# A change to a kernel

A Trainium2 kernel in Tile. Each change is traced through the code before it is run; then its result is given, and at the end why.

## The inputs

From the reference program:

~~~python
D_MODEL = 1024
BATCH = 1
SEQ = 4096
DEPTH = 1
DEC_BATCH = 1
DEC_SEQ = 64
PAST_LEN = 1024
CHUNK = 64
D_MIX = 2 * D_MODEL
D_A = D_MIX // 2
GMLP_HEADS = 8
GMLP_HEAD_DIM = D_A // GMLP_HEADS
GMLP_CHUNK = 128
D_B = D_MIX - D_A
SSM_HEAD_DIM = 64
SSM_HEADS = D_B // SSM_HEAD_DIM
SSM_GROUPS = 2
SSM_STATE = 128
GN = SSM_GROUPS * SSM_STATE
CONV_W = 4
CONV_DIM = D_B + 2 * GN
SSD_CHUNK = CHUNK
D_IN_PROJ = 3 * D_A + D_B + CONV_DIM + SSM_HEADS
SPLITS = (D_A, 2 * D_A, 3 * D_A, 3 * D_A + D_B, 3 * D_A + D_B + CONV_DIM)
EPS = 1e-5
kernel_name = "hybrid_gmlp_ssd_streaming_step"
_first_inputs = setup_inputs
_narrow_inputs = setup_inputs
~~~

The reference program's inputs, by name, type and shape:

~~~text
x_prompt: float32 [1, 4096, 1024]
x_sample: float32 [1, 64, 1024]
state_ssm: float32 [1, 1, 16, 64, 128]
state_conv: float32 [1, 1, 3, 1536]
norm_in_w: float32 [1, 1024]
w_in: float32 [1, 1024, 5648]
gmlp_ln_w: float32 [1, 1024]
gmlp_ln_b: float32 [1, 1024]
gmlp_ws: float32 [1, 8, 128, 128]
gmlp_bs: float32 [1, 8, 128]
conv_w: float32 [1, 4, 1536]
conv_b: float32 [1, 1536]
dt_bias: float32 [1, 16]
a_log: float32 [1, 16]
d_skip: float32 [1, 16]
ssm_norm_w: float32 [1, 1024]
w_out: float32 [1, 2048, 1024]
norm_f_w: float32 [1024]
~~~

## The kernel

This version passes the check below. Parts that the changes do not touch are left out, as marked.

~~~python
from contextlib import ExitStack
import concourse.bass as bass
import concourse.tile as tile
from concourse import mybir
from concourse.masks import make_identity
from concourse._compat import with_exitstack
F32 = mybir.dt.float32
F32R = mybir.dt.float32r
AF = mybir.ActivationFunctionType
ALU = mybir.AluOpType
PSUM = bass.MemoryType.PSUM
DRAM = bass.MemoryType.DRAM
P = 128
EPS = 1e-5
ADD, SUB = ALU.add, ALU.subtract
# ... lines 16 to 19 left out
HEADS = 16
HD = 64
GROUPS = 2
NST = 128
CONV = DB + 2 * GROUPS * NST
CT = CONV // P
# ... lines 26 to 28 left out
SB = 6
# ... lines 30 to 37 left out
def bc(ap, axis, shape):
    return ap.unsqueeze(axis).to_broadcast(shape)
# ... lines 40 to 68 left out
):
# ... lines 70 to 82 left out
    keep = ctx.enter_context(tc.tile_pool(name="keep", bufs=1))
    dram = ctx.enter_context(tc.tile_pool(name="dram", bufs=1, space=DRAM))
    ab, where = [], {}
    for bi, chunks in enumerate(blocks):
        n = chunks[-1][0] + chunks[-1][1]
        ab.append(dram.tile([2 * D, n], F32, tag=f"ab{bi}", name=f"ab{bi}"))
        for off, L, gc, smp in chunks:
            where[gc] = (bi, off)
    ident = keep.tile([P, P], F32, tag="ident", name="ident")
    make_identity(nc, ident)
# ... lines 93 to 97 left out
    NPR = 8 + 8 + 4 * CT + CT + 8 + 8
    prm = keep.tile([P, NPR], F32, tag="prm", name="prm")
    LNW, LNB, CW, CB, SNW, DSK = 0, 8, 16, 16 + 4 * CT, 16 + 5 * CT, 24 + 5 * CT
    def rsqrt_mean(out, ss, scale):
        dve.tensor_scalar(out, ss, scale, EPS, ALU.mult, ALU.add)
        pool.tensor_tensor(out, out, mhalf[: out.shape[0]].to_broadcast(list(out.shape)), ALU.pow)
    late = []
    def phase1(p2):
# ... lines 106 to 119 left out
        wk = right(est, "wk", 2)
# ... lines 121 to 134 left out
        dtb = cst.tile([P, HEADS], F32, tag="dtb", name="dtb")
        ab_ = cst.tile([P, HEADS], F32, tag="ab_", name="ab_")
# ... lines 137 to 149 left out
        def save_conv(nm, dst, tag="x"):
            row = wk.tile([P, P], F32, tag=tag, name="crow", padded_shape=[P, D], bufs=4)
            t = wk.tile([P, 3, CT], F32, tag="cvo", name="cvo", bufs=1)
            dve.tensor_copy(t, carry[nm].rearrange("p c k -> p k c"))
            pt = psf()
            pe.transpose(pt[: 3 * CT, :P], t.rearrange("p k c -> p (k c)"), ident)
# ... lines 156 to 158 left out
        def save_state(dst):
            t = wk.tile([P, 8, P], F32, tag="x", name="sto", bufs=4)
            for q in range(2):
                pt = ps4()
                for i in range(4):
                    j = 4 * q + i
                    pe.transpose(
                        pt[:, i, :], S[:, j // 4, 2 * (j % 4) : 2 * (j % 4) + 2, :].rearrange("p h d -> p (h d)"), ident
# ... lines 167 to 171 left out
        def fetch_state(src):
            t = wk.tile([P, 8, P], F32, tag="x", name="sti", bufs=4)
            sp.dma_start(t, src[0, 0].rearrange("h p n -> (h p) n").rearrange("(j q) n -> q j n", q=P))
            return t
        def set_state(t):
            for q in range(2):
                pt = ps4()
                for i in range(4):
                    pe.transpose(pt[:, i, :], t[:, 4 * q + i, :], ident)
# ... lines 181 to 206 left out
        class Operands:
# ... lines 208 to 220 left out
            def fetch(self, n=99):
                while self.cols and n:
# ... lines 223 to 232 left out
                    if u[0] == "v":
                        if spare:
                            t = wk.tile([P, 4 * WGD], F32, tag="acb", name="wa12")
# ... lines 236 to 251 left out
                    if spare:
                        raw[n1] = wk.tile([P, h], F32, tag="ea", name="wa11")
                        raw[n2] = wk.tile([P, h], F32, tag="xdt", name="wa12")
# ... lines 255 to 339 left out
        def halves(chunks):
            return [(off, L, gc, smp) for off, L, gc, smp in chunks]
        def xrows(chunks, kh, T, tag="acb"):
# ... lines 343 to 346 left out
            def load(ci):
                off, L, gc, smp = chunks[ci]
                t = wk.tile([P, D], F32, tag=tag, name="xt", padded_shape=[P, 4 * WGD])
# ... lines 350 to 354 left out
            def norm(ci):
                off, L, gc, smp = chunks[ci]
                t = held[ci]
                if kh == 0:
                    sq = wk.tile([P, D], mybir.dt.bfloat16, tag="xh", name="sqj", bufs=1)
                    ss = wk.tile([P, 1], F32, tag="ss1", name="ss1", bufs=4)
                    act.activation(sq[:L], t[:L], AF.Square, accum_out=ss[:L])
                    rsqrt_mean(rsx[:L, ci : ci + 1], ss[:L], 1.0 / D)
                dve.tensor_scalar(t[:L, : D // 2], t[:L, : D // 2], rsx[:L, ci : ci + 1], None, ALU.mult)
            def turn(ci):
                off, L, gc, smp = chunks[ci]
                t = held.pop(ci)
                pt = ps4()
                for i in range(4):
                    pe.transpose(pt[:, i, :L], t[:L, i * P : (i + 1) * P], ident[:L, :L])
                for i in range(4):
                    k = 4 * kh + i
                    act.activation(xq[:, k, off : off + L], pt[:, i, :L], AF.Copy, scale=nwt[:, k : k + 1])
# ... lines 373 to 381 left out
        def right_operands(start=False):
# ... lines 383 to 385 left out
            sl = [slice(2 * i, 2 * i + 2) for i in range(2)]
# ... lines 387 to 415 left out
        def last_operands():
            T = sum(c[1] for c in blocks[-1])
# ... lines 418 to 424 left out
            return [lambda i=i: split(slice(2 * i, 2 * i + 2)) for i in range(4)]
# ... lines 426 to 458 left out
        def rows0_norm(ci):
            t = rows0[ci]
            sq = wk.tile([P, D], mybir.dt.bfloat16, tag="xh", name="sqj", bufs=1)
            ss = wk.tile([P, 1], F32, tag="ss1", name="ss1", bufs=4)
            act.activation(sq, t, AF.Square, accum_out=ss)
            rsqrt_mean(rsx[:, ci : ci + 1], ss, 1.0 / D)
            dve.tensor_scalar(t, t, rsx[:, ci : ci + 1], None, ALU.mult)
        def rows0_turn(ci, kh):
            t, xq = rows0[ci], xq_view(TS)
            pt = ps4()
            for i in range(4):
                k = 4 * kh + i
                pe.transpose(pt[:, i, :], t[:, k * P : (k + 1) * P], ident)
            for i in range(4):
                k = 4 * kh + i
                o = xq[:, k, ci * P : (ci + 1) * P]
                if kh:
                    dve.tensor_scalar(o, pt[:, i, :], nwt[:, k : k + 1], None, ALU.mult)
                else:
                    act.activation(o, pt[:, i, :], AF.Copy, scale=nwt[:, k : k + 1])
# ... lines 479 to 495 left out
            sp.dma_start(ab_, a_log[0].partition_broadcast(P))
            sp.dma_start(
                crow[: 3 * CT, :], state_conv[0, 0].rearrange("k c -> (k c)").rearrange("(r q) -> r q", q=P)
            )
            for hq in range(2):
                sp.dma_start(wsl[hq], gmlp_ws[0, 4 * hq : 4 * hq + 4].rearrange("h t s -> t h s"))
                sp.dma_start(
                    bsb[hq], gmlp_bs[0, 4 * hq : 4 * hq + 4].rearrange("h t -> (h t)").partition_broadcast(P)
                )
        def vectors():
            dve.tensor_copy(drow, bc(dsm, 2, [8, 2, HD]))
            pt = psf()
            pe.transpose(pt[:, :DSK], prow[:DSK, :], ident[:DSK, :DSK])
            pe.transpose(pt[:, DSK:NPR], drow.rearrange("j t q -> j (t q)"), ident[:8, :8])
            dve.tensor_copy(prm, pt[:, :NPR])
            act.activation(ab_, ab_, AF.Exp)
            dve.tensor_scalar(ab_, ab_, -1.0, None, ALU.mult)
            pt = psf()
            pe.transpose(pt[:, : 3 * CT], crow[: 3 * CT, :], ident[: 3 * CT, : 3 * CT])
            dve.tensor_copy(
                carry["s"].rearrange("p c k -> p k c"), pt[:, : 3 * CT].rearrange("p (k c) -> p k c", k=3)
            )
        def mixing_weights(hq):
            dve.memset(wsl[hq][0:64, :, 64:P], 0.0)
            pt = ps4()
            for i in range(4):
                pe.transpose(pt[:, i, :], wsl[hq][:, i, :], ident)
            dve.tensor_copy(wst[:, 4 * hq : 4 * hq + 4, :], pt)
        def mixing_bias(hq):
            pt = ps4()
            pe.matmul(pt, ones, wst[:, 4 * hq : 4 * hq + 4, :], start=True, stop=True)
            for i in range(4):
                h = 4 * hq + i
                dve.scalar_tensor_tensor(
                    bT[:, h, :], pt[:, i, :], prm[:, LNB + h : LNB + h + 1], bsb[hq][:, i * P : (i + 1) * P],
                    ALU.mult, ALU.add,
                )
        for ci in range(3):
            rows0_load(ci)
        ops.fetch(1)
        for ci in range(3, SB):
            rows0_load(ci)
        ops.fetch()
        parameters()
        dve.memset(carry["p"], 0.0)
        dve.memset(S, 0.0)
        ro = right_operands(True)
        for ci in range(3):
            rows0_norm(ci)
        ops.ahead(1)
        for ci in range(3):
            rows0_turn(ci, 0)
        run(ro[1])
        for ci in range(3):
            rows0_turn(ci, 1)
        ops.ahead()
        run(ro[2])
        turns0 = [[lambda ci=ci, kh=kh: rows0_turn(ci, kh) for kh in range(2)] for ci in range(SB)]
        hooks = {
            0: ([lambda ci=ci: rows0_norm(ci) for ci in (3, 4, 5)] + turns0[3], turns0[4]),
            1: (turns0[5] + ro["T1"] + ro["T2"] + ro["T4"] + ro[4], []),
            2: (ro[6] + ro["T3"], []),
            3: (ro[7], []),
            4: (ro[5], []),
            5: (ro[3], []),
        }
        pend = []
        class Block:
            def __init__(self, bi):
                self.bi, self.chunks = bi, blocks[bi]
                self.C = len(self.chunks)
                self.T = self.chunks[-1][0] + self.chunks[-1][1]
                self.full = [c for c in self.chunks if c[1] == P]
# ... lines 569 to 575 stand in the diff
                off, L, gc, smp = self.chunks[ci]
                mv = wk.tile([P, 2], F32, tag="mv", name="mv")
                dve.bn_aggr(mv[:L], self.bst[:L, ci].rearrange("p a b -> p (a b)"))
                rs = wk.tile([P, 1], F32, tag="rs1", name="rs1", bufs=4)
                rsqrt_mean(rs[:L], mv[:L, 1:2], 1.0)
                dve.tensor_scalar(rows, rows, mv[:L, 0:1], rs[:L, 0:1], ALU.subtract, ALU.mult)
            def mix(self, h):
                full = len(self.full)
                cgroups = [list(range(i, min(i + 4, full))) for i in range(0, full, 4)]
                if full < self.C:
                    cgroups.append([self.C - 1])
                V = self.V(h)
                for cg in cgroups:
                    L = self.chunks[cg[0]][1]
                    n = len(cg)
                    pt = ps4()
                    for i, ci in enumerate(cg):
                        pe.matmul(pt[:, i, :L], V[:L, ci, :], wst[:L, h, :L], start=True, stop=True)
                    dve.scalar_tensor_tensor(
                        V[:, cg[0] : cg[0] + n, :L],
                        pt[:, :n, :L],
                        prm[:, LNW + h : LNW + h + 1],
                        bc(bT[:, h, :L], 1, [P, n, L]),
                        ALU.mult,
                        ALU.add,
                    )
            def decay(self):
                C, dtr, chunks = self.C, self.dtr, self.chunks
                CH = C * HEADS
                f = lambda t: t[:, :C].rearrange("p c h -> p (c h)")
                t0, t1, t2 = (
                    wk.tile([P, SB, HEADS], F32, tag=("cbm", "bth", "btl")[i], name=f"sp{i}", bufs=1)
                    for i in range(3)
                )
                x_, a_, b_, c_ = f(dtr), f(t0), f(t1), f(t2)
                def one():
                    dve.scalar_tensor_tensor(a_, x_, -1.0, x_, ALU.mult, ALU.min)
                    act.activation(a_, a_, AF.Exp)
                def two():
                    dve.tensor_scalar(b_, a_, 2.0, None, ALU.add)
                    dve.reciprocal(b_, b_)
                    dve.tensor_tensor(a_, a_, b_, ALU.mult)
                    dve.tensor_tensor(b_, a_, a_, ALU.mult)
                    dve.tensor_scalar(c_, b_, 1.0 / 15, 1.0 / 13, ALU.mult, ALU.add)
                def three():
                    for m in (11, 9, 7, 5, 3, 1):
                        dve.tensor_tensor(c_, c_, b_, ALU.mult)
                        dve.tensor_scalar(c_, c_, 1.0 / m, None, ALU.add)
                def four():
                    dve.tensor_tensor(c_, c_, a_, ALU.mult)
                    dve.tensor_scalar(c_, c_, 2.0, None, ALU.mult)
                    dve.scalar_tensor_tensor(x_, x_, 0.0, c_, ALU.max, ALU.add)
                    dve.tensor_tensor(t0[:, :C], dtr[:, :C], bc(ab_, 1, [P, C, HEADS]), ALU.mult)
                    if chunks[-1][3] and chunks[-1][1] < P:
                        dve.memset(t0[chunks[-1][1] :, C - 1, :], 0.0)
# ... lines 631 to 642 stand in the diff
                acb = wk.tile([P, 8, P], F32, tag="acb", name="acb")
                r0 = ci * HEADS + 8 * gi
                sp.dma_start(
                    acb.rearrange("p h t -> p (h t)"),
                    self.acd[r0 : r0 + 8, :].rearrange("h t -> (h t)").partition_broadcast(P),
                )
                self.sh[ci, gi] = {"acb": acb}
            def ssd_shared(self, ci):
                off, L, gc, smp = self.chunks[ci]
                cs = slice(off, off + L)
                xb = self.xb
                pcb = ps4()
                for gi in range(GROUPS):
                    pe.matmul(pcb[:L, gi, :L], xb(8 + gi)[:, cs], xb(10 + gi)[:, cs], start=True, stop=True)
                    pe.transpose(pcb[:L, 2 + gi, :], xb(8 + gi)[:, cs], ident)
                self.sh[ci] = {"pcb": pcb}
            def ssd_shared2(self, ci):
                off, L, gc, smp = self.chunks[ci]
                s = self.sh[ci]
                pcb = s.pop("pcb")
                cbm = wk.tile([P, GROUPS, P], F32, tag="cbm", name="cbm", bufs=1)
                dve.tensor_tensor(cbm[:L, :, :L], pcb[:L, 0:2, :L], bc(triu[:L, :L], 1, [L, 2, L]), ALU.mult)
                bth = wk.tile([P, GROUPS, P], F32R, tag="bth", name="bth", bufs=1)
                btl = wk.tile([P, GROUPS, P], F32R, tag="btl", name="btl", bufs=1)
                act.copy(bth[:L], pcb[:L, 2:4, :])
                dve.tensor_tensor(btl[:L], pcb[:L, 2:4, :], bth[:L].bitcast(F32), ALU.subtract)
                s["cbm"], s["bt"] = cbm, (bth, btl)
            def ssd_decay(self, ci, gi):
# ... lines 671 to 679 stand in the diff
                for e in range(2):
                    act.activation(
                        ea[64 * e : 64 * e + 64, :, :L],
                        acb[64 * e : 64 * e + 64, :, :L].rearrange("p (j e) t -> p j e t", e=2)[:, :, e, :],
                        AF.Exp,
                    )
                s["dte"], s["ea"] = dte, ea
            def ssd_m(self, ci, gi):
                off, L, gc, smp = self.chunks[ci]
# ... lines 689 to 702 stand in the diff
                px = ps4()
                for i in range(4):
                    pe.transpose(px[:L, i, :], self.xb(4 * gi + i)[:, cs], ident)
# ... lines 706 to 711 stand in the diff
                xdt = wk.tile([P, 8, HD], F32, tag="xdt", name="xdt")
                dve.tensor_tensor(
                    xdt[:L],
                    px[:L].rearrange("p a (b c) -> p (a b) c", b=2),
                    bc(self.dtr[:L, ci, h0 : h0 + 8], 2, [L, 8, HD]),
# ... lines 717 to 722 stand in the diff
                s = self.sh[ci, gi]
                M, xdt = s["acb"], s["xdt"]
                py = ps4()
                for i in range(8):
                    e = i % 2
                    pe.matmul(py[64 * e : 64 * e + 64, i // 2, :L], xdt[:L, i, :], M[:L, i, :L], start=True, stop=True)
                po = ps4()
                for j in range(4):
                    pe.matmul(
                        po[:, j, :L],
                        S[:, gi, 2 * j : 2 * j + 2, :].rearrange("p h d -> p (h d)"),
                        self.xb(10 + gi)[:, cs],
                        start=True,
                        stop=True,
                    )
                s["py"], s["po"] = py, po
            def ssd_xd(self, ci, gi):
                off, L, gc, smp = self.chunks[ci]
                s = self.sh[ci, gi]
                xdt, dte = s["xdt"], s["dte"]
                dve.tensor_tensor(xdt[:L], xdt[:L], bc(dte[:L, 0, :], 2, [L, 8, HD]), ALU.mult)
                xh = wk.tile([P, 8, HD], F32R, tag="xh", name="xh", bufs=1)
                act.copy(xh[:L], xdt[:L])
                s["xh"] = xh
            def ssd_y2(self, ci, gi):
                off, L, gc, smp = self.chunks[ci]
                s = self.sh[ci, gi]
                ea = s["ea"]
                dve.tensor_tensor(ea[:, :, :L], s.pop("po")[:, :, :L], ea[:, :, :L], ALU.mult)
                dve.tensor_tensor(ea[:, :, :L], s.pop("py")[:, :, :L], ea[:, :, :L], ALU.add)
            def ssd_xl(self, ci, gi):
                off, L, gc, smp = self.chunks[ci]
                s = self.sh[ci, gi]
# ... lines 756 to 769 stand in the diff
                bth, btl = self.sh[ci]["bt"]
                pst = pss.tile([P, 8, HD], F32, tag="ss", name="pst")
                pe.matmul(pst, bth[:L, gi, :], s["xh"][:L], start=True, stop=False)
                pe.matmul(pst, bth[:L, gi, :], s["xl"][:L], start=False, stop=False)
                pe.matmul(pst, btl[:L, gi, :], s["xh"][:L], start=False, stop=True)
                s["pst"] = pst
            def ssd_state2(self, ci, gi):
                s = self.sh.pop((ci, gi))
                dve.tensor_tensor(S[:, gi], S[:, gi], bc(s["dte"][:, 1, :], 2, [P, 8, HD]), ALU.mult)
                dve.tensor_tensor(S[:, gi], S[:, gi], s["pst"], ALU.add)
            def ssd_steps(self, before=None, after=None):
                us = [(ci, gi) for ci in range(self.C) for gi in range(GROUPS)]
                out = []
                add = lambda f, *a: out.append(lambda: f(*a))
                add(self.ssd_fetch, *us[0])
                add(self.ssd_shared, 0)
                add(self.ssd_fetch, *us[1])
                add(self.ssd_decay, *us[0])
                add(self.ssd_m, *us[0])
                add(self.ssd_x, *us[0])
                add(self.ssd_shared2, 0)
                add(self.ssd_xdt, *us[0])
                add(self.ssd_m2, *us[0])
                for i, u in enumerate(us):
                    nx = us[i + 1] if i + 1 < len(us) else None
                    if before:
                        out += before(*u)
                    add(self.ssd_y, *u)
                    if nx:
                        add(self.ssd_decay, *nx)
                    add(self.ssd_xd, *u)
                    if nx:
                        add(self.ssd_m, *nx)
                    add(self.ssd_xl, *u)
                    add(self.ssd_y2, *u)
# ... lines 805 to 812 stand in the diff
                        add(self.ssd_xdt, *nx)
                    add(self.ssd_state2, *u)
                    if nx:
                        if nx[1] == 0:
                            add(self.ssd_shared2, nx[0])
                        add(self.ssd_m2, *nx)
                        if i + 2 < len(us):
                            add(self.ssd_fetch, *us[i + 2])
                    if after:
                        out += after(*u)
                return out
            def sumsq(self, ssum):
                chunks, full = self.chunks, self.full
                def f(pt):
                    for ci, (off, L, gc, smp) in enumerate(chunks):
                        pe.matmul(pt[:L, ci : ci + 1], ssum[:, off : off + L], ones[:, 0:1], start=True, stop=True)
                    n, g0 = len(full), full[0][2]
                    rsqrt_mean(rsb[:, g0 : g0 + n], pt[:, :n], 1.0 / DB)
                    for ci in range(n, len(chunks)):
                        off, L, gc, smp = chunks[ci]
                        rsqrt_mean(rsb[:L, gc : gc + 1], pt[:L, ci : ci + 1], 1.0 / DB)
                return f
        class Strassen(Block):
            def __init__(self, bi):
                super().__init__(bi)
                self.BC = arena[:, : 4 * TS].rearrange("p (c t) -> p c t", c=4)
                self.X = arena[:, 4 * TS : CT * TS].rearrange("p (c t) -> p c t", c=8)
# ... lines 840 to 845 stand in the diff
                self.alloc(SB)
                V = self.Vt
                for vg in range(2):
                    gl, gr = 2 * vg, 2 * vg + 1
                    for iq, q in enumerate(ORDER):
                        hi, lo = ops.get(self.bi, ("v", vg), q)
                        thi, tlo = hop[q][:, 0], hop[q][:, 1]
                        pvs = []
                        for i in range(HC):
                            pv = pm()[:, :WGD]
                            for j in range(4):
                                a, b = thi[:, j, i * P : (i + 1) * P], tlo[:, j, i * P : (i + 1) * P]
                                pe.matmul(pv, a, hi[:, j, :], start=(j == 0), stop=False)
                                pe.matmul(pv, a, lo[:, j, :], start=False, stop=False)
                                pe.matmul(pv, b, hi[:, j, :], start=False, stop=(j == 3))
                            pvs.append(pv)
                        before, after = hooks.pop(7 * vg + iq, ([], [])) if self.bi == 0 else ([], [])
                        run(before)
                        ops.ahead()
                        fill.tick()
                        for i, pv in enumerate(pvs):
                            c11, c12 = V[:, i, gl], V[:, HC + i, gl]
                            c21, c22 = V[:, i, gr], V[:, HC + i, gr]
                            stat = lambda c, g: dve.bn_stats(self.bst[:, c, g, :], V[:, c, g, :WG])
                            self.add_up(q, pv, (c11, c12, c21, c22))
                            if q == 2:
                                stat(i, gl)
                            elif q == 7:
                                stat(i, gr)
                            elif q == 5:
                                stat(HC + i, gr)
                            elif q == 3:
                                stat(HC + i, gl)
                        run(after)
                        while pend and q == 7 and vg == 0:
                            pend.pop()(psf())
                dve.tensor_tensor(
                    self.dtr.rearrange("p c (g n) -> p c g n", g=4),
                    V[:, :, :, WG:],
                    bc(dtb.rearrange("p (g n) -> p g n", g=4), 1, [P, SB, 4, 4]),
                    ADD,
                )
            def products(self, u, place, hold=None):
                cs = [place(i, j) for i in (1, 2) for j in (1, 2)]
                for q in ORDER:
                    hi, lo = ops.get(self.bi, u, q)
                    thi, tlo = hop[q][:, 0], hop[q][:, 1]
                    b = pm()[:, :N2]
                    for j in range(4):
                        pe.matmul(b, hi[:, j, :], thi[:, j, :], start=j == 0, stop=False)
                        pe.matmul(b, hi[:, j, :], tlo[:, j, :], start=False, stop=False)
                        pe.matmul(b, lo[:, j, :], thi[:, j, :], start=False, stop=j == 3)
                    ops.ahead()
                    yield q
                    if len(cs[0].shape) == 3:
                        b = b.rearrange("p (c t) -> p c t", c=HC)
                    self.add_up(q, b, cs, hold)
            def add_up(self, q, b, cs, hold=None):
                c11, c12, c21, c22 = cs
                if q == 1:
                    act.copy(c12, b)
                elif q == 2:
                    dve.tensor_tensor(c11, b, c12, ADD)
                elif q == 4:
                    if hold is None:
                        act.copy(c21, b)
                    else:
                        hold.append(b)
                elif q == 6:
                    dve.tensor_tensor(c12, b, c12, ADD)
                elif q == 7:
                    dve.tensor_tensor(c22, b, c12, ADD)
# ... lines 918 to 926 left out
            def conv(self, i):
# ... lines 928 to 933 left out
                half = lambda j: slice(3 + (j - 1) * N2, 3 + j * N2)
                self.unit(("c", i), lambda a, j: raws[a - 1][:, half(j)])
                out = []
                for c, raw in zip(pair, raws):
                    o = self.xb(c)
                    cw = lambda k, c=c: prm[:, CW + k * CT + c : CW + k * CT + c + 1]
                    def one(o=o, raw=raw, cw=cw, c=c):
                        act.activation(
                            o, raw[:, 3 : 3 + TS], AF.Identity, bias=prm[:, CB + c : CB + c + 1], scale=cw(3)
                        )
                        dve.scalar_tensor_tensor(o, raw[:, 2 : 2 + TS], cw(2), o, ALU.mult, ALU.add)
                    def two(o=o, raw=raw, cw=cw):
                        dve.scalar_tensor_tensor(o, raw[:, 1 : 1 + TS], cw(1), o, ALU.mult, ALU.add)
                    def three(o=o, raw=raw, cw=cw, c=c):
                        dve.scalar_tensor_tensor(o, raw[:, 0:TS], cw(0), o, ALU.mult, ALU.add)
# ... lines 949 to 952 left out
            def u_unit(self, i):
                ts = [ring.tile([P, TS + 6], F32, tag="at", name="ut") for _ in range(2)]
                half = lambda j: slice((j - 1) * N2, j * N2)
                self.unit(("u", i), lambda a, j: ts[a - 1][:, half(j)])
                def mul(a):
                    t3 = ts[a][:, :TS].rearrange("p (c t) -> p c t", c=SB)
                    dve.tensor_tensor(self.V(2 * i + a), t3, self.V(2 * i + a), ALU.mult)
                return [lambda: mul(1), lambda: mul(0)]
            def g_unit(self, i):
                ts = [ring.tile([P, TS + 6], F32, tag="at", name="at") for _ in range(2)]
                half = lambda j: slice((j - 1) * N2, j * N2)
                self.unit(("g", i), lambda a, j: ts[a - 1][:, half(j)])
                out = []
                for a in range(2):
                    h = 2 * i + a
                    def gate(t=ts[a], h=h):
                        t3 = t[:, :TS].rearrange("p (c t) -> p c t", c=SB)
                        dve.tensor_tensor(t3, self.V(h), t3, ALU.mult)
# ... lines 971 to 978 left out
            def z_fin(self, t, acc):
                def one():
                    x3 = self.xb(t).rearrange("p (c t) -> p c t", c=SB)
                    dve.tensor_tensor(x3, x3, self.V(t), ALU.mult)
                    sp.dma_start(ab[self.bi][D + t * P : D + (t + 1) * P, :], self.xb(t))
# ... lines 984 to 991 left out
            def run(self):
                bi = self.bi
                if bi == 0:
                    fill.over(14)
                    fill.later += [lambda: None] * 7 + [vectors]
                    fill.later += [lambda f=f, hq=hq: f(hq) for f in (mixing_weights, mixing_bias) for hq in range(2)]
                self.v_stage()
                fill.flush()
                for ci in range(SB):
                    fill.later.append(
                        lambda ci=ci: self.layer_norm(ci, self.Vt[:, ci, :, :WG])
                    )
                dec = self.decay()
                fill.later += dec[:2]
                fill.later += [lambda h=h: self.mix(h) for h in range(4)] + dec[2:4]
                fill.later += [lambda: self.mix(4), lambda: self.mix(5), dec[4], lambda: self.mix(6), dec[5], lambda: self.mix(7)]
                fill.over(38)
                for i in range(6):
                    fill.urgent(self.conv(i), 5)
                fill.tick()
                while fill.later:
                    fill.later.pop(0)()
                fill.later += self.ssd_steps()
                fill.over(8 * 7 - 2)
                for i in range(4):
                    fill.urgent(self.u_unit(i), 4)
                    fill.urgent(self.g_unit(i), 6)
                fill.flush()
                nxt = blocks[bi + 1]
                final = bi + 1 == last_b
                T2 = sum(c[1] for c in nxt)
                fill.later += xrows(nxt, 0, T2)
                ro = right_operands() if not final else None
                if not final:
                    fill.later += ro["T1"]
                accs = []
                def acc():
                    if not accs:
                        accs.append(ring.tile([P, TS + 6], F32, tag="at", name="ssum"))
                    return accs[0]
                fill.over(13)
                self.unit(("z", 0), self.z_place(0))
                fill.urgent(self.z_silu(0) + self.z_fin(0, acc) + self.z_fin(1, acc), 6)
                self.unit(("z", 1), self.z_place(1))
                fill.flush()
                fill.later += self.z_silu(1) + self.z_fin(2, acc) + self.z_fin(3, acc)
                rows = xrows(nxt, 1, T2)
                if final:
                    fill.later += rows + last_operands()
                else:
                    fill.later += rows[:4] + ro[1] + rows[4:]
                    for nm in (2, "T2", "T4", 4, 6, "T3", 7, 5, 3):
                        fill.later += ro[nm]
                fill.over(15)
                duo = [self.products(("z", i), self.z_place(i)) for i in (2, 3)]
                for _ in range(8):
                    for g in duo:
                        if next(g, None) is not None:
                            fill.tick()
                fill.flush()
                tail = []
                for i in (2, 3):
                    tail += self.z_silu(i)
                for t in range(4, 8):
                    tail += self.z_fin(t, acc)
                run(tail)
                pend.append(self.sumsq(acc()))
        for bi in range(last_b):
            Strassen(bi).run()
        est.close()
        big = right(st, "big_last")
        wk = right(sst, "wk_last", 2)
        p2.open_a()
# ... lines 1065 to 1070 stand in the diff
                bi, chunks, C, T, full = self.bi, self.chunks, self.C, self.T, self.full
                TP = P * len(full)
                hhi, hlo = hops_last["h"]
                segs = [(0, 0, TP, "p"), (TP + 3, TP, T - TP, "s")]
                self.Vt = big.tile([P, GH, C, P], F32, tag="V", name="V")
                self.XB = big.tile([P, CT, T], F32, tag="XB", name="XB")
                ssum = p2.wr.tile([P, T], F32, tag="ssum", name="ssum")
                wdt = big.tile([P, KT, HEADS], F32, tag="wdt", name="wdt")
                sp.dma_start(wdt, w_in[0, :, DT0 : DT0 + HEADS].rearrange("(k p) c -> p k c", p=P))
                V = self.Vt
                Vf = V.rearrange("p h c t -> p h (c t)")
                self.alloc(C)
                dve.memset(self.dtr, 0.0)
                nw_done = [0]
                def wsplit(raw_ap, hi_ap, lo_ap):
                    act.copy(hi_ap, raw_ap)
                    eng = pool if nw_done[0] % 2 else dve
                    eng.tensor_tensor(lo_ap, raw_ap, hi_ap.bitcast(F32), ALU.subtract)
                def wtriple():
                    n = 4 * WGD
                    return (
                        wp.tile([P, n], F32, tag="wx", name="raw", bufs=3),
                        big.tile([P, n], F32R, tag="whi", name="whi", bufs=3),
                        big.tile([P, n], F32R, tag="wlo", name="wlo", bufs=3),
                    )
                def wtile(col):
                    raw, hi, lo = (t[:, : KT * P].rearrange("p (k c) -> p k c", k=KT) for t in wtriple())
                    sp.dma_start(raw, w_in[0, :, col : col + P].rearrange("(k p) c -> p k c", p=P))
                    wsplit(raw, hi, lo)
                    nw_done[0] += 1
                    return hi, lo
                def vtile(q, kh):
                    raw, hi, lo = (t.rearrange("p (k c) -> p k c", k=4) for t in wtriple())
                    r0 = kh * 4 * P
                    sp.dma_start(
                        raw[:, :, :WG],
                        w_in[0, r0 : r0 + 4 * P, V0 + q * WG : V0 + (q + 1) * WG].rearrange("(k p) c -> p k c", p=P),
                    )
                    wsplit(raw[:, :, :WG], hi[:, :, :WG], lo[:, :, :WG])
                    wsplit(wdt[:, 4 * kh : 4 * kh + 4, 4 * q : 4 * q + 4], hi[:, :, WG:], lo[:, :, WG:])
                    return hi, lo
                order = list(range(8, CT)) + list(range(8))
                wreqs = [(vtile, q, kh) for q in range(4) for kh in range(2)]
                wreqs += [(wtile, X0 + c * P) for c in order]
                for h in range(GH):
                    wreqs += [(wtile, U0 + h * P), (wtile, G0 + h * P)]
                wreqs += [(wtile, Z0 + t * P) for t in range(8)]
                wready = []
                def prefetch(n):
                    while len(wready) < n and wreqs:
                        r = wreqs.pop(0)
                        wready.append((r, r[0](*r[1:])))
                def getw(*req):
                    prefetch(1)
                    r, w = wready.pop(0)
                    assert r == req, (r, req)
                    return w
                prefetch(3)
                for q in range(4):
                    vw = [getw(vtile, q, 0), getw(vtile, q, 1)]
                    prefetch(1)
                    pvs = [pm() for _ in range(C)]
                    for kh in range(2):
                        for ci in range(C):
                            off, L, gc, smp = chunks[ci]
                            pv = pvs[ci]
                            hi, lo = vw[kh]
                            for kk in range(4):
                                k = 4 * kh + kk
                                a, b = hhi[:, k, off : off + L], hlo[:, k, off : off + L]
                                pe.matmul(pv[:L, :WGD], a, hi[:, kk, :], start=(k == 0), stop=False)
                                pe.matmul(pv[:L, :WGD], a, lo[:, kk, :], start=False, stop=False)
                                pe.matmul(pv[:L, :WGD], b, hi[:, kk, :], start=False, stop=(k == KT - 1))
# ... lines 1144 to 1152 left out
                for ci, (off, L, gc, smp) in enumerate(chunks):
                    self.layer_norm(ci, V[:L, :, ci, :])
                    if smp:
                        vo = wk.tile([P, GH, P], F32, tag="x", name="vo", bufs=4)
                        lw = wk.tile([P, GH, P], F32, tag="x", name="lw", bufs=4)
                        sp.dma_start(lw[:L].rearrange("p h t -> p (h t)"), gmlp_ln_w[0].partition_broadcast(L))
                        dve.tensor_tensor(vo[:L], V[:L, :, ci, :], lw[:L], ALU.mult)
                        lb = wk.tile([P, GH, P], F32, tag="x", name="lb", bufs=4)
# ... lines 1161 to 1171 left out
                def conv(i):
# ... lines 1173 to 1175 left out
                    raw = wk.tile([P, T + 6], F32, tag="cvr", name="cvr")
# ... lines 1177 to 1181 left out
                    for so, t0_, n, nm in segs:
                        o = self.XB[:, c, t0_ : t0_ + n]
                        cw = lambda k: prm[:, CW + k * CT + c : CW + k * CT + c + 1]
                        dve.tensor_scalar(
                            o, raw[:, so + 3 : so + 3 + n], cw(3), prm[:, CB + c : CB + c + 1], ALU.mult, ALU.add
                        )
                        for k in (2, 1, 0):
                            dve.scalar_tensor_tensor(o, raw[:, so + k : so + k + n], cw(k), o, ALU.mult, ALU.add)
                        dve.tensor_copy(carry[nm][:, c, :], raw[:, so + n : so + n + 3])
                    act.activation(self.XB[:, c, :T], self.XB[:, c, :T], AF.Silu)
                def uproj(h):
# ... lines 1193 to 1195 left out
                    dve.tensor_tensor(Vf[:, h, :T], pp, Vf[:, h, :T], ALU.mult)
                def gproj(h):
# ... lines 1198 to 1202 left out
                    dve.tensor_tensor(at[:, :T], Vf[:, h, :T], at[:, :T], ALU.mult)
# ... lines 1204 to 1209 left out
                def zfin(t):
                    dve.tensor_tensor(Vf[:, t, :T], self.XB[:, t, :T], Vf[:, t, :T], ALU.mult)
# ... lines 1212 to 1227 left out
                def before(ci, gi):
                    if not chunks[ci][3] or gi:
                        return []
                    return [lambda: save_state(ssm_prompt), lambda: set_state(self.sh["state"])]
                def after(ci, gi):
# ... lines 1233 to 1235 left out
                    if (ci, gi) == (C - 2, 0):
                        out.append(lambda: self.sh.update(state=fetch_state(state_ssm)))
# ... lines 1238 to 1272 left out
    class Phase2:
        KH = KT // 2
        N = D // 2
# ... lines 1276 to 1287 left out
        def open_c(self):
            self.wb.append(self.pool("wb1"))
            self.wk = self.pool("wk2")
# ... lines 1291 to 1303 left out
        def prep_w(self, br, j, r):
            lc, rc = slice(0, self.N), slice(self.N, D)
            for kh in range(2):
                if br:
                    i = SNW + kh * self.KH + j
                    act.activation(r[kh], r[kh], AF.Copy, scale=prm[:, i : i + 1])
# ... lines 1310 to 1331 left out
        def load(self, br, gc):
            L = P if gc < NCH else LS
            bi, off = where[gc]
            t = self.raw_tile().rearrange("p (k t) -> p k t", k=KT)[:, :, :L]
            sp.dma_start(t, ab[bi].rearrange("(k p) t -> p k t", p=P)[:, br * KT : (br + 1) * KT, off : off + L])
# ... lines 1337 to 1349 left out
        def rows(self, br, gc):
            L = P if gc < NCH else LS
            t = self.wk.tile([P, D], F32, tag="x", name="xt", bufs=4)
# ... lines 1353 to 1371 left out
        def accum(self, br, gc, t, c, src, L=P):
            if br:
                dve.scalar_tensor_tensor(t[:L, c], src, rsb[:L, gc : gc + 1], t[:L, c], ALU.mult, ADD)
            else:
                dve.tensor_tensor(t[:L, c], src, t[:L, c], ADD)
        def finish(self, br, gc, t):
# ... lines 1378 to 1381 left out
            ss = self.wk.tile([P, 2], F32, tag="ss2", name="ss2", bufs=4)
            sq = self.wk.tile([P, D], mybir.dt.bfloat16, tag="sq2", name="sq2")
            act.activation(sq[:L], t[:L], AF.Square, accum_out=ss[:L, 0:1])
            rsqrt_mean(ss[:L, 1:2], ss[:L, 0:1], 1.0 / D)
            dve.scalar_tensor_tensor(t[:L], t[:L], ss[:L, 1:2], self.nfb[:L], ALU.mult, ALU.mult)
            sp.dma_start(y_prompt[0, gc * P : (gc + 1) * P, :] if gc < NCH else y_sample[0], t[:L])
        def tmp(self, tag, bufs=1):
            return self.wk.tile([P, self.N], F32, tag=tag, name=tag, bufs=bufs)
        def pair(self, br, gc, A, t0, t1, steps=None):
            lc, rc = slice(0, self.N), slice(self.N, D)
# ... lines 1392 to 1417 left out
        def single(self, br, gc):
            lc, rc = slice(0, self.N), slice(self.N, D)
# ... lines 1420 to 1435 left out
        def main(self):
# ... lines 1437 to 1441 left out
            self.nfb = self.wk.tile([P, D], F32, tag="nfb", name="nfb")
# ... lines 1443 to 1526 left out
~~~

## The check

Each version is built for the chip and then run in the instruction-level simulator with its race detector on. The run must end, and the outputs must be finite and agree with the reference within bounds. A version can fail by a data race, a semaphore race, a deadlock, NaN or inf, wrong values, a read of memory that it has not written, or a refusal by the build. The simulator fills memory that was never written with NaN and refuses most reads of bytes that still belong to an earlier tile. Tile gives a tile its slot at its first write; tiles of one tag take their slots in the order in which the code first writes them, while other ready work may be reordered; a deadlock over slots is found when the kernel is built.

## Change 1, to the kernel above

~~~diff
--- before.py
+++ after.py
@@ -569,7 +569,7 @@
                 self.sh = {}
             def alloc(self, maxc):
                 self.dtr = wk.tile([P, maxc, HEADS], F32, tag="dtr", name="dtr")
-                self.acu = wk.tile([P, maxc, HEADS], F32, tag="acu", name="acu")
+                self.nac = wk.tile([P, maxc, HEADS], F32, tag="acu", name="nac")
                 self.bst = wk.tile([P, maxc, 4, 6], F32, tag="bst", name="bst")
                 self.acd = dram.tile([maxc * HEADS, P], F32, tag=f"acd{self.bi}", name=f"acd{self.bi}")
             def layer_norm(self, ci, rows):
@@ -631,12 +631,12 @@
                 def cumsum():
                     pt = psf()
                     pe.matmul(pt[:, :CH], triu, f(t0), start=True, stop=True)
-                    dve.tensor_copy(f(self.acu), pt[:, :CH])
+                    dve.tensor_scalar(f(self.nac), pt[:, :CH], -1.0, None, ALU.mult)
                 def spread():
                     pt = psf()
-                    pe.transpose(pt[:CH, :P], f(self.acu), ident)
+                    pe.transpose(pt[:CH, :P], f(self.nac), ident)
                     acT = wk.tile([P, P], F32, tag="xl", name="acT", bufs=1)
-                    dve.tensor_copy(acT[:CH], pt[:CH, :P])
+                    dve.tensor_scalar(acT[:CH], pt[:CH, :P], -1.0, None, ALU.mult)
                     sp.dma_start(self.acd[:CH], acT[:CH])
                 return [one, two, three, four, cumsum, spread]
             def ssd_fetch(self, ci, gi):
@@ -671,9 +671,9 @@
                 off, L, gc, smp = self.chunks[ci]
                 h0 = 8 * gi
                 s = self.sh[ci, gi]
-                acb, acu = s["acb"], self.acu
+                acb, nac = s["acb"], self.nac
                 dte = wk.tile([P, 2, 8], F32, tag="dte", name="dte")
-                dve.tensor_tensor(dte[:, 0, :], acb[:, :, L - 1], acu[:, ci, h0 : h0 + 8], ALU.subtract)
+                dve.tensor_tensor(dte[:, 0, :], acb[:, :, L - 1], nac[:, ci, h0 : h0 + 8], ALU.add)
                 dve.tensor_copy(dte[:, 1, :], acb[:, :, L - 1])
                 act.activation(dte, dte, AF.Exp)
                 ea = wk.tile([P, 4, P], F32, tag="ea", name="ea")
@@ -689,14 +689,15 @@
                 h0 = 8 * gi
                 M = self.sh[ci, gi]["acb"]
                 for i in range(8):
-                    dve.tensor_scalar(
-                        M[:L, i, :L], M[:L, i, :L], self.acu[:L, ci, h0 + i : h0 + i + 1], 0.0, ALU.subtract, ALU.min
+                    act.activation(
+                        M[:L, i, :L], M[:L, i, :L], AF.Exp, bias=self.nac[:L, ci, h0 + i : h0 + i + 1]
                     )
-                act.activation(M[:L, :, :L], M[:L, :, :L], AF.Exp)
             def ssd_m2(self, ci, gi):
                 off, L, gc, smp = self.chunks[ci]
                 M, cbm = self.sh[ci, gi]["acb"], self.sh[ci]["cbm"]
-                dve.tensor_tensor(M[:L, :, :L], M[:L, :, :L], bc(cbm[:L, gi, :L], 1, [L, 8, L]), ALU.mult)
+                dve.scalar_tensor_tensor(
+                    M[:L, :, :L], M[:L, :, :L], 1.0, bc(cbm[:L, gi, :L], 1, [L, 8, L]), ALU.min, ALU.mult
+                )
             def ssd_x(self, ci, gi):
                 off, L, gc, smp = self.chunks[ci]
                 cs = slice(off, off + L)
@@ -706,6 +707,7 @@
                 self.sh[ci, gi]["px"] = px
             def ssd_xdt(self, ci, gi):
                 off, L, gc, smp = self.chunks[ci]
+                cs = slice(off, off + L)
                 h0 = 8 * gi
                 s = self.sh[ci, gi]
                 px = s.pop("px")
@@ -717,6 +719,10 @@
                     ALU.mult,
                 )
                 s["xdt"] = xdt
+                for j in range(4):
+                    o = self.xb(4 * gi + j)[:, cs]
+                    dcol = DSK + 4 * gi + j
+                    act.activation(o, o, AF.Copy, scale=prm[:, dcol : dcol + 1])
             def ssd_y(self, ci, gi):
                 off, L, gc, smp = self.chunks[ci]
                 cs = slice(off, off + L)
@@ -756,14 +762,10 @@
                 xl = wk.tile([P, 8, HD], F32R, tag="xl", name="xl", bufs=1)
                 dve.tensor_tensor(xl[:L], s["xdt"][:L], s["xh"][:L].bitcast(F32), ALU.subtract)
                 s["xl"] = xl
-            def ssd_y3(self, ci, gi, js):
+            def ssd_y3(self, ci, gi):
                 off, L, gc, smp = self.chunks[ci]
-                cs = slice(off, off + L)
-                ea = self.sh[ci, gi]["ea"]
-                for j in js:
-                    o = self.xb(4 * gi + j)[:, cs]
-                    dcol = DSK + 4 * gi + j
-                    dve.scalar_tensor_tensor(o, o, prm[:, dcol : dcol + 1], ea[:, j, :L], ALU.mult, ALU.add)
+                x4 = self.x4(gi)[:, :, off : off + L]
+                dve.tensor_tensor(x4, x4, self.sh[ci, gi]["ea"][:, :, :L], ALU.add)
             def ssd_state(self, ci, gi):
                 off, L, gc, smp = self.chunks[ci]
                 s = self.sh[ci, gi]
@@ -805,8 +807,7 @@
                     if nx:
                         add(self.ssd_x, *nx)
                     add(self.ssd_state, *u)
-                    add(self.ssd_y3, *u, (0, 1))
-                    add(self.ssd_y3, *u, (2, 3))
+                    add(self.ssd_y3, *u)
                     if nx:
                         if nx[1] == 0:
                             add(self.ssd_shared, nx[0])
@@ -840,6 +841,8 @@
                 self.Vt = arena[:, CT * TS :].rearrange("p (c g n) -> p c g n", c=SB, g=4)
             def xb(self, c):
                 return self.X[:, c] if c < 8 else self.BC[:, c - 8]
+            def x4(self, gi):
+                return self.X[:, 4 * gi : 4 * gi + 4]
             def V(self, h):
                 return head(self.Vt, h)
             def v_stage(self):
@@ -1065,6 +1068,8 @@
         class Last(Block):
             def xb(self, c):
                 return self.XB[:, c]
+            def x4(self, gi):
+                return self.XB[:, 4 * gi : 4 * gi + 4]
             def V(self, h):
                 return self.Vt[:, h]
             def run(self):
~~~

### Trace

1. Hunks in order.
 - `alloc`: `acu` becomes `nac`, same tag "acu" and same shape.
 - `cumsum`: the PSUM evacuation now multiplies by -1. `spread`: transposes `nac` and negates while writing `acT`.
 - `ssd_decay`: subtract of `acu` becomes add of `nac`.
 - `ssd_m`: eight DVE subtract/min instructions plus one Exp become eight ACT Exp instructions with a per-partition bias. `ssd_m2`: a min with 1.0 is fused before the mask multiply.
 - `ssd_xdt`: four in-place ACT Copy instructions scale X by the D column. `ssd_y3`: four multiply-adds become one add over a new view `x4`.
 - `ssd_steps`: one `ssd_y3` call. `x4` is added in `Strassen` and `Last`.

2. Sign of the cumulative sum. Let a be the cumulative sum, from `triu` times t0 = dt * ab_. `ab_` is -exp(a_log), so a falls with time. `nac` = -a. The transpose gives -a by head and token, and `acT` = -(-a) = a. Negation is exact in fp32, so DRAM `acd` and the broadcast `acb` hold the same a as before. One trip: a = -3.25 gives nac 3.25, acT -3.25, acb -3.25. The sign is consistent.

3. Does each PSUM reader stay legal? `dve.tensor_scalar(f(self.nac), pt[:, :CH], -1.0, None, ALU.mult)` has one PSUM input and an SBUF output. With C = 6, CH = 96, which is 384 bytes of a bank. `spread` reads pt[:96, :128] and writes acT[:96]; the DMA reads `acT[:CH]`, exactly the written rows. The DMA and the later `ssd_fetch` of `self.acd` go through Tile's tracked DRAM tile.

4. `ssd_decay`: dte[:,0,:] = acb[:,:,L-1] + nac[:,ci,h0:h0+8] = a(L-1) - a(s). This is the former value. For unit (0,0) h0 = 0; for (5,1) h0 = 8 and columns 8..15 of 16. In the 64-row sample chunk, `dve.memset(t0[chunks[-1][1] :, C - 1, :], 0.0)` clears rows 64..127. `nac` is therefore written on all 128 rows and stays at the total there. No unwritten byte is read.

5. Is the Exp bias on the right side? M[s, i, t] holds a(t), and the bias is nac[s, ci, h0+i] = -a(s). ACTIVATE computes func(scale * in + bias), so the result is exp(a(t) - a(s)), matching the old subtract. The bias slice is a [L,1] fp32 SBUF operand with the partitions of M. For i = 0, 3, 7 the columns are h0, h0+3, h0+7, inside 16.

6. Does the Exp overwrite M before `ssd_decay` has used it? The order of adds is `ssd_decay(*us[0])` then `ssd_m(*us[0])`, and in the loop `ssd_decay(*nx)` then `ssd_m(*nx)`. The `ea` Exp and the dte reads precede the in-place writes in trace order, so Tile records the dependence on the same `acb` tile.

7. The clamp moved. Formerly min(a(t)-a(s), 0) came before Exp. Now for t < s the exponent is positive. At t = 0, s = 127 it is the sum of |dt*A| over 127 tokens. Above about 88.7 the fp32 Exp is +inf. Then `1.0, bc(cbm...), ALU.min, ALU.mult` makes min(inf, 1) = 1, and `cbm` at t < s is pcb times a zero of triu, so the product is 0. The min precedes the multiply, so inf * 0 is never formed.
 For t >= s the exponent is at most 0 apart from rounding, and min(e, 1) equals exp(min(x, 0)). The values agree.

8. Does +inf reach a stored intermediate? That depends on a_log, dt_bias and the projection scale, whose values are not printed. With |A| of 16 and dt of 0.06 the sum is about 122, enough for inf; with |A| near 1 and dt 0.1 it is about 13. The stated check demands finite outputs, and M is finite after `ssd_m2`. Whether an infinite intermediate by itself stops the run is not settled by the printed lines. This remains an open risk.

9. `ssd_m2` operands: M and cbm are both SBUF fp32 starting at partition 0, hence the same quadrant. Output shape is [L,8,L], as is the broadcast. `cbm` is written by `ssd_shared2`, added before `ssd_m2` at the start and again when `nx[1] == 0`. All good there.

10. X scaled early: who still needs the unscaled X? `ssd_x` transposes xb(4*gi+i)[:, cs] into px, and it is added before `ssd_xdt` for each unit. `xdt` is formed from px in PSUM, not from X. The transposes are recorded readers of those bytes, so the ACT writes wait for them. B and C are xb(8..11) and are untouched. Convolution carry in `Last` is copied from `raw`, not X.
 Unit (0,0) scales tiles 0..3, columns of chunk 0; (0,1) tiles 4..7; (5,1) tiles 4..7, chunk 5. Each tile and chunk pair is scaled once, since each unit calls `ssd_xdt` once.

11. Is the column right? `dcol = DSK + 4 * gi + j` is the old expression, 0..7 past DSK, inside NPR. `prm` is written by `vectors` before the SSD steps. `AF.Copy` with a tensor scale is a form the engine's affine supports: scale may be a per-partition pointer. The result D*x is rounded once before the add, which is at most a rounding-level change.

12. `ssd_y3`: x4 is [128, 4, L] from X[:, 4gi:4gi+4] and ea[:, :, :L] is [128, 4, L]. The head group fits: gi = 1 gives tiles 4..7. In `Last`, XB has tiles 0..7 as X, with the same indexing. The L = 64 chunk uses off:off+64. Both inputs are SBUF at partition 0. `ssd_y2` writes ea in full before this add, and `ssd_state2`, which pops the record, comes after `ssd_y3`.

13. Later users: `z_fin` and `zfin` multiply X by V after the SSD steps (`fill.flush()` precedes z units in `Strassen`). They see D*x + y as before.

14. Slots: no new tile or tag. The `acb` tile still ends its life at `ssd_y`, and `px` is released after the one DVE read in `ssd_xdt`. ScalarE gains seven instructions in `ssd_m` and four in `ssd_xdt` on one FIFO; none waits for something issued behind it in trace order. The "xl" slot for acT is unchanged.

15. Name check: each printed `self.acu` is replaced. Left-out lines cannot be inspected, but they are marked as untouched.

16. Weighing. Algebra, shapes, operand rules and ordering come out sound. The riskiest new access is the unclamped Exp in `ssd_m`; it is closed for the outputs by `ALU.min, ALU.mult` in `ssd_m2`, min first against 1.0. The residual risk is a finiteness check on the intermediate itself should the decay sum exceed 88. The forecast is that the version passes, with an infinite intermediate as the likeliest way to be wrong.

Verdict before the run: it passes the check (chance of passing: 64 in 100).

### Result

The version produced NaN or inf.

~~~text
NonfiniteError: dt.float32@acb_2258_set+256:[[1024, 128], [1, 128]]_acted has 1156 nonfinite elements, 7.0556640625%
~~~

## Trying a fix

Step 8 named this open risk. In the message, `+256` over rows of 1024 is slice `i` = 2 of `acb`, and 1156 of 128 x 128 values are 7.0556640625%. The exponent must be bounded before the Exp; `ssd_m2` is too late.

~~~diff
--- before.py
+++ after.py
@@ -689,7 +689,10 @@
                 h0 = 8 * gi
                 M = self.sh[ci, gi]["acb"]
+                dve.scalar_tensor_tensor(
+                    M[:L, :, :L], M[:L, :, :L], -1.0, bc(self.nac[:L, ci, h0 : h0 + 8], 2, [L, 8, L]), ALU.mult, ALU.max
+                )
                 for i in range(8):
                     act.activation(
-                        M[:L, i, :L], M[:L, i, :L], AF.Exp, bias=self.nac[:L, ci, h0 + i : h0 + i + 1]
+                        M[:L, i, :L], M[:L, i, :L], AF.Exp, bias=self.nac[:L, ci, h0 + i : h0 + i + 1], scale=-1.0
                     )
             def ssd_m2(self, ci, gi):
~~~

The new line stores max(-a(t), -a(s)), so `scale=-1.0` and the bias give min(a(t), a(s)) - a(s), never above 0. The Exp stays near or below 1, and the lower half keeps its values. No tile is added; the in-place write follows the reads in `ssd_decay`. The remaining risks are the broadcast operand beside an in-place output and a fault in the early scaling of X that this one hid. Both look small. Chance of passing: 90 in 100.

The patched version passed the check.

The run confirms that `ssd_m` with its exponent bounded before the Exp passes, with `nac`, `x4` and the early scaling of X kept; the patched version was not run on a chip. The half that keeps its values is t >= s, which is the upper half of `M[s, t]` and the one that `triu` keeps; the text before the run called it the lower half. The patch removes the inf that the message reports. It gives up part of the change: a DVE pass over `M` stands before the eight Exps again. The `1.0` with `ALU.min` in `ssd_m2` is now redundant but for rounding and could go.

## Why change 1 failed

The check lists "NaN or inf" among the failures, and the message shows that it is applied to the result of an instruction on the way, not only to the outputs. The passing kernel applied `0.0, ALU.subtract, ALU.min` before Exp, so the masked half never had a positive exponent.

On a chip, min(inf, 1.0) gives 1 and the zero of `cbm` masks it, so by the code's arithmetic only the checker objects; not run.

The trace in hindsight. Step 7 found the overflow and its masking correctly. Step 8 read the check too narrowly: "The stated check demands finite outputs, and M is finite after `ssd_m2`". The check also lists "NaN or inf" as a failure of its own, without limiting it to the outputs. The printed lines left open whether an intermediate counts, as step 8 said; the message settles that it does. Step 16 then closed the risk "for the outputs" with a `min` that runs after the Exp.

Step 8 also set two invented decay sizes side by side. The input values are not printed, so the size of the sum could not be computed. The removed `0.0, ALU.subtract, ALU.min` was however the only bound on the exponent, over a sum of up to 127 steps, with `ab_` an exponential of `a_log` and 16 heads. Those facts called for a lower chance of passing. Steps 2, 5 and 6, on the sign, the bias and the order, hold on recount.

To carry over. When a clamp moves from before an Exp to after it, check that the exponent cannot overflow the Exp in the masked half either, and treat an inf written by the Exp itself as a failure of this check, even if the next instruction removes it.
